# A change to a kernel

A Trainium2 kernel in raw Bass. Each change is traced through the code before it is run; then its result is given, and at the end why.

## The inputs

From the reference program:

~~~python
D_MODEL = 2048
BATCH = 1
SEQ = 256
DEPTH = 1
CHUNK = 64
N_MEM = 256
POOL_WINDOWS = (2, 4, 8, 16)
POOL_GROUPS = len(POOL_WINDOWS)
POOL_WIDTH = D_MODEL
POOL_GROUP_DIM = POOL_WIDTH // POOL_GROUPS
SSD_EXPAND = 2
SSD_INNER = SSD_EXPAND * D_MODEL
SSD_HEAD_DIM = 64
SSD_HEADS = SSD_INNER // SSD_HEAD_DIM
SSD_GROUPS = 8
SSD_STATE = 128
SSD_CONV = 4
SSD_CONV_DIM = SSD_INNER + 2 * SSD_GROUPS * SSD_STATE
N_BRANCH = 2
IN_COLS = POOL_WIDTH + SSD_INNER + SSD_CONV_DIM + SSD_HEADS + N_BRANCH * D_MODEL
X_HEADS = 4
X_HEAD_DIM = 128
X_WIDTH = X_HEADS * X_HEAD_DIM
D_FF = 5632
EPS = 1e-6
kernel_name = "hybrid_pool_ssd_macaron_sandwich_block"
~~~

The reference program's inputs, by name, type and shape:

~~~text
x: float32 [1, 256, 2048]
mem: float32 [1, 256, 2048]
ffn1_pre_g: float32 [1, 2048]
ffn1_w1: float32 [1, 2048, 5632]
ffn1_w3: float32 [1, 2048, 5632]
ffn1_w2: float32 [1, 5632, 2048]
ffn1_post_g: float32 [1, 2048]
mix_pre_g: float32 [1, 2048]
w_in: float32 [1, 2048, 16448]
b_gate: float32 [1, 4096]
pool_w: float32 [1, 4, 512, 512]
pool_scale: float32 [1, 2048]
w_pool_out: float32 [1, 2048, 2048]
conv_w: float32 [1, 4, 6144]
conv_b: float32 [1, 6144]
dt_bias: float32 [1, 64]
a_log: float32 [1, 64]
d_skip: float32 [1, 64]
ssd_norm_g: float32 [1, 4096]
w_ssd_out: float32 [1, 4096, 2048]
w_mix_out: float32 [1, 2048, 2048]
mix_post_g: float32 [1, 2048]
xattn_pre_g: float32 [1, 2048]
mem_norm_g: float32 [1, 2048]
w_q: float32 [1, 2048, 512]
w_k: float32 [1, 2048, 512]
w_v: float32 [1, 2048, 512]
w_xo: float32 [1, 512, 2048]
xattn_post_g: float32 [1, 2048]
ffn2_pre_g: float32 [1, 2048]
ffn2_w1: float32 [1, 2048, 5632]
ffn2_w3: float32 [1, 2048, 5632]
ffn2_w2: float32 [1, 5632, 2048]
ffn2_post_g: float32 [1, 2048]
~~~

## The kernel

This version passes the check below. Parts that the changes do not touch are left out, as marked.

~~~python
from contextlib import ExitStack
import concourse.bass as bass
from concourse import mybir
ALU = mybir.AluOpType
ACT = mybir.ActivationFunctionType
F32 = mybir.dt.float32
F32R = mybir.dt.float32r
BF16 = mybir.dt.bfloat16
AX = mybir.AxisListType
P = 128
RING = 4
AHEAD = 3
CK = 2
NCOL = 512
# ... lines 15 to 18 left out
X_HEADS = 4
KB = 1024
BASE = 16512
def hybrid_block(nc, x, mem, ffn1_pre_g, ffn1_w1, ffn1_w3, ffn1_w2, ffn1_post_g, mix_pre_g, w_in, b_gate,
# ... lines 23 to 26 left out
    _, S, D = x.shape
    DFF = ffn1_w1.shape[2]
    INNER = w_ssd_out.shape[1]
    CONV = conv_w.shape[2]
# ... lines 31 to 33 left out
    T = S // P
    KD = D // P
    M = NCOL // P
    NJ = D // NCOL
    NP = DFF // NCOL
    CD = KD // CK
    CF = DFF // P // CK
# ... lines 41 to 83 left out
    def first(name):
        return jobs[name][1]
    def end(name):
        return jobs[name][1] + jobs[name][2]
    def slot(name):
        return jobs[name][0] % 2
    def moved(name):
        return jobs[name][0] // 2 + 1
# ... lines 92 to 118 left out
    with ExitStack() as ctx:
# ... lines 120 to 122 left out
        wh = at("wh", 16, [P, RING, CK, NCOL], F32R)
        wl = at("wl", 32, [P, RING, CK, NCOL], F32R)
# ... lines 125 to 127 left out
        hidh = at("hidh", 96, [P, DFF // P, S], F32R)
        hidl = at("hidl", 140, [P, DFF // P, S], F32R)
# ... lines 130 to 145 left out
        bT = at("bT", 140, [P, M, S])
        cT = at("cT", 144, [P, M, S])
        bc_in = at("bc_in", 148, [P, M, S])
        x_in = at("x_in", 164, [P, M, S])
        E = at("E", 140, [P, HPG, 3 * P])
# ... lines 151 to 170 left out
        memh = at("memh", 96, [P, KD, S], F32R)
        meml = at("meml", 112, [P, KD, S], F32R)
# ... lines 173 to 175 left out
        V = at("V", 148, [P, T, NCOL])
# ... lines 177 to 188 left out
        ssq_job = stat[:, 0:8].rearrange("p (t j) -> p t j", t=T)
        ssum, sv, ss, sr, ssq_res, sr_u, sr_q = (stat[:, 8 + 2 * i:10 + 2 * i] for i in range(7))
# ... lines 191 to 196 left out
        PS_COL, NG_COL, CW_COL, CB_COL = 5 * KD, 6 * KD, 8 * KD, 8 * KD + 192
        J = ctx.enter_context(nc.psum_tensor("J", [P, 2, T, NCOL], F32))
        A = ctx.enter_context(nc.psum_tensor("A", [P, 2, T, NCOL], F32))
        def tok(s):
            return J[:, s]
# ... lines 202 to 206 left out
        def sem(name):
            return ctx.enter_context(nc.semaphore(name))
# ... lines 209 to 212 left out
        used = sem("used")
        evacuated = [sem("evacuated0"), sem("evacuated1")]
# ... lines 215 to 229 left out
        normed = sem("normed")
# ... lines 231 to 254 left out
        yn_low = sem("yn_low")
        merged = sem("merged")
        mem_loaded = sem("mem_loaded")
        mem_squares = sem("mem_squares")
        mem_normed = sem("mem_normed")
# ... lines 260 to 265 stand in the diff
        o_low = sem("o_low")
        stored = sem("stored")
        def lin(static, i, per):
            return static if i is None else i * per + static
        CONVS = ["B0", "C0", "B1", "C1", ("x", 0)]
        def panel(w, k, col):
            return w[k * CK * P:(k + 1) * CK * P, col].rearrange("(k p) n -> p k n", p=P)
        C1 = D + INNER
        C3 = C1 + CONV + HEADS
# ... lines 275 to 277 left out
        def _(sp):
            sp.dma_start(ident[:], identity).then_inc(ident_loaded, 16)
            chunk = [0]
            def load(src, i=None, per=0, view=None, top=False):
                c = chunk[0]
                r = c % RING
                if i is not None or c >= RING:
                    sp.wait_ge(low, lin(c - RING + 1, i, per))
                if top and i is not None:
                    sp.sem_inc(panels, 1)
                dst = raw[:, r] if view is None else view(r)
                sp.dma_start(dst, src).then_inc(loaded[r], 16)
# ... lines 290 to 298 left out
            def ffn(f, w1, w3, w2, first_ahead=lambda k: None):
# ... lines 300 to 309 left out
                with sp.Fori(0, NJ // 2) as i:
                    for o in range(2):
                        col = bass.ds(i * (2 * NCOL) + o * NCOL, NCOL)
# ... lines 313 to 362 left out
        def _(pool):
            def load_row(name, src, i=None):
                s = slot(name)
                pool.wait_ge(evacuated[s], lin(number(name) // 2, i, 1))
# ... lines 367 to 375 left out
            nb = CONV // P
            for n in range(2):
                pool.dma_start(rows[0:2 * nb, 1 + n, :], cw[2 * nb * n:2 * nb * (n + 1), :]).then_inc(rows_loaded, 16)
            pool.dma_start(rows[0:nb, 3, :], conv_b[0].rearrange("(b p) -> b p", p=P)).then_inc(rows_loaded, 16)
            down_rows(0, ffn1_post_g)
            pool.wait_ge(used, end(("down", 0, NJ - 1)))
# ... lines 382 to 389 left out
            def load_csb(g):
                for t in range(T):
                    pool.dma_start(csb[:, :, t, :], cs_dram[t:t + 1, bass.ds(g * HPG, HPG), :].to_broadcast([P, HPG, P])).then_inc(csb_loaded, 16)
# ... lines 393 to 400 left out
            pool.wait_ge(used, end(("ssd_out", NJ - 1)))
# ... lines 402 to 408 left out
        def _(pe):
            chunk = [0]
            def take(i=None, per=0):
                c = chunk[0]
                pe.wait_ge(high, lin(c + 1, i, per))
                pe.wait_ge(low, lin(c + 1, i, per))
                chunk[0] += 1
                return c % RING
            def claim(name, i=None, per=1):
                n = number(name)
                if n >= 2:
                    pe.wait_ge(evacuated[n % 2], lin(n // 2, i, per))
            def token_chunks(name, xh, xl, ks, last_k, i=None, per=0, before=None):
                o = tok(slot(name))
                for k in ks:
                    if before is not None:
                        before(k)
                    r = take(i, per)
                    for kk in range(CK):
                        for t in range(T):
                            a, b = xh[:, k * CK + kk, t * P:(t + 1) * P], xl[:, k * CK + kk, t * P:(t + 1) * P]
                            nc.tensor.matmul(o[:, t], b, wh[:, r, kk], start=(k == 0 and kk == 0), stop=False)
                            nc.tensor.matmul(o[:, t], a, wh[:, r, kk], start=False, stop=False)
# ... lines 432 to 437 stand in the diff
                    if before is not None:
                        before(k)
                    r = take(i, per)
                    for kk in range(CK):
                        a, b = xh[:, k * CK + kk], xl[:, k * CK + kk]
                        for m in range(M):
                            h, l = wh[:, r, kk, m * P:(m + 1) * P], wl[:, r, kk, m * P:(m + 1) * P]
                            nc.tensor.matmul(o[:, m], h, b, start=(k == 0 and kk == 0 and m % 2 == 0), stop=False,
                                             skip_group_check=True)
                            nc.tensor.matmul(o[:, m], h, a, start=False, stop=False, skip_group_check=True)
                            mm = nc.tensor.matmul(o[:, m], l, a, start=False,
                                                  stop=(k == last_k and kk == CK - 1), skip_group_check=True)
                    mm.then_inc(used, 1)
            def claim_area(k, name, i=None, per=1):
                n = use(k, name) - 1
                if n >= 1:
                    pe.wait_ge(t_moved[k], lin(n, i, per))
# ... lines 455 to 468 left out
            def pre_wait(n):
                def before(k):
# ... lines 471 to 480 left out
            def ffn(f):
                def turn_hidden(j, i=None):
                    pe.wait_ge(evacuated[slot(("up", f, 0))], lin(moved(("up", f, j)), i, 1))
                    claim_area(0, ("hidden", f, j), i)
                    turn(0, hid)
                def pair(i=None):
# ... lines 487 to 491 left out
                    before = pre_wait(n) if i is None else None
                    token_chunks(("gate", f, 0), uh, ul, range(0, 2), CD - 1, i, 2 * CD, before)
                    if i is None:
# ... lines 495 to 497 left out
                    token_chunks(("gate", f, 0), uh, ul, range(2, 3), CD - 1, i, 2 * CD, before)
                    if i is not None:
                        turn_hidden(0, i - 1)
                    token_chunks(("gate", f, 0), uh, ul, range(3, CD), CD - 1, i, 2 * CD, before)
                    if i is None and f == 0:
                        pe.wait_ge(cols_ready, 4)
                    claim(("up", f, 0), i)
                    token_chunks(("up", f, 0), uh, ul, range(CD), CD - 1, i, 2 * CD)
# ... lines 506 to 519 stand in the diff
            pe.wait_ge(first_row_loaded, 16)
            nc.tensor.transpose(J[:, 0, 0, 0:KD], rows[0:KD, 0, :], ident[0:KD, 0:KD]).then_inc(cols_ready, 1)
            turn_res(0, (1,))
            pe.wait_ge(cols_ready, 2)
            ffn(0)
            claim("pin0")
            turn_res(1, (0, 1))
            feature_chunks("pin0", uh, ul, range(0, 2), CD - 1, before=pre_wait(1))
            turn_res(1, (2, 3))
            feature_chunks("pin0", uh, ul, range(2, 7), CD - 1, before=pre_wait(1))
            pe.wait_ge(normed, 2)
            claim_area(0, "rbc")
            nc.tensor.matmul(A[:, 0, 0, 0:S], ones[:], diag[:].rearrange("p t n -> p (t n)"), start=True, stop=True).then_inc(t_ready[0], 1)
            feature_chunks("pin0", uh, ul, range(7, CD), CD - 1, before=pre_wait(1))
# ... lines 534 to 538 left out
            for k in range(KD):
                nc.tensor.matmul(o, wdh[:, k], ul[:, k], start=(k == 0), stop=False)
                nc.tensor.matmul(o, wdh[:, k], uh[:, k], start=False, stop=False)
                mm = nc.tensor.matmul(o, wdl[:, k], uh[:, k], start=False, stop=(k == KD - 1))
            mm.then_inc(used, 1)
# ... lines 544 to 548 left out
            pe.wait_ge(evacuated[slot("dt")], moved("dt"))
# ... lines 550 to 577 left out
            def cb(half, pair):
                pe.wait_ge(bc_silu, 2 * half + 2)
                claim_area(1, ("cb", 2 * half + pair))
                for q in range(2):
                    m = 2 * pair + q
                    nc.tensor.matmul(A[:, 1, q, 0:S], bT[:, m, 0:P], cT[:, m, :], start=True, stop=True)
                    mm = nc.tensor.matmul(A[:, 1, q, S:S + P], bT[:, m, P:S], cT[:, m, P:S], start=True, stop=True)
                mm.then_inc(t_ready[1], 1)
# ... lines 586 to 592 left out
            def turn_y(g0, i=None):
                pe.wait_ge(y_normed, lin(g0 + 1, i, 1))
                claim_area(0, ("yT", g0), i, 2)
                turn(0, yb)
            def group(i=None):
# ... lines 598 to 611 left out
                pe.wait_ge(xc_silu, lin(1, i, 1))
# ... lines 613 to 618 left out
                pe.wait_ge(w_ready, lin(1, i, 1))
                pe.wait_ge(xdt_ready, lin(1, i, 1))
                claim_area(1, ("Y", 0), i)
                for h in range(HPG):
# ... lines 623 to 625 left out
                    mm = nc.tensor.matmul(A[:, 1, 1, c], E[:, h, 2 * P:3 * P], Xdt[:, 1, c], start=False, stop=True)
                mm.then_inc(t_ready[1], 1)
# ... lines 628 to 669 left out
            feature_chunks("q", uh, ul, range(0, 2), CD - 1, before=pre_wait(2))
            turn_res(2, (2, 3))
            feature_chunks("q", uh, ul, range(2, CD), CD - 1, before=pre_wait(2))
            claim("v")
            token_chunks("v", memh, meml, range(0, 1), CD - 1)
            pe.wait_ge(evacuated[slot("k")], moved("k"))
            pe.wait_ge(evacuated[slot("q")], moved("q"))
            for t in range(T):
                claim_area(t, f"score{t}")
                for h in range(X_HEADS):
                    mm = nc.tensor.matmul(area(t)[:, h], qT[:, h, t * P:(t + 1) * P], kT[:, h], start=True, stop=True)
                mm.then_inc(t_ready[t], 1)
            token_chunks("v", memh, meml, range(1, 7), CD - 1)
            pe.wait_ge(probs_scaled, T)
            for mt in range(T):
                claim_area(mt, f"probT{mt}")
                for h in range(X_HEADS):
# ... lines 687 to 705 stand in the diff
                token_chunks(("xo", j), oh, ol, range(0, 1), CX - 1)
                if j == 0:
                    pe.wait_ge(evacuated[slot("attend")], moved("attend"))
                token_chunks(("xo", j), oh, ol, range(1, CX), CX - 1)
            ffn(1)
            assert chunk[0] == NCH
        @block.scalar
        def _(act):
            at_chunk = [0]
            act.dma_start(rows[0:KD, 0, :], ffn1_pre_g[0].rearrange("(b p) -> b p", p=P)).then_inc(first_row_loaded, 16)
            def advance(i=None, per=0):
                c = at_chunk[0] + AHEAD
                at_chunk[0] += 1
                if c < NCH:
                    r = c % RING
                    act.wait_ge(loaded[r], lin(16 * (c // RING + 1), i, 16 * per // RING))
                    if i is not None or c >= RING:
                        act.wait_ge(used, lin(c - RING + 1, i, per))
                    nc.scalar.activation(wh[:, r], raw[:, r], ACT.Copy).then_inc(high, 1)
            def to(n, i=None, per=0):
                assert at_chunk[0] <= n, (at_chunk[0], n)
                while at_chunk[0] < n:
                    advance(i, per)
            def done(i=None, per=0):
                act.wait_ge(used, lin(at_chunk[0], i, per))
            def first_split(r):
                act.wait_ge(loaded[r], 16)
                nc.scalar.activation(wh[:, r], raw[:, r], ACT.Copy).then_inc(high, 1)
            roots = [0]
            def root(n, i=None, ap=slice(0, T)):
                act.wait_ge(var_ready, lin(n, i, 1))
                nc.scalar.activation(ss[:, ap], sv[:, ap], ACT.Sqrt).then_inc(root_ready, 1)
            def fetch_root(n):
                nc.scalar.activation(stat[:, 28 + n:29 + n], ident[:, 0:1], ACT.Sqrt)
            def next_root(ap=slice(0, T)):
                roots[0] += 1
                root(roots[0], None, ap)
# ... lines 743 to 755 left out
            def res_square(n, t):
                if n == 0:
                    for q in range(4):
                        act.wait_ge(x_loaded[q], 16)
                else:
                    act.wait_ge(res_ready, updates_before(n + 1))
                nc.scalar.activation(F[:, t], res[:, t], ACT.Square, accum_out=ssq_res[:, t:t + 1]).then_inc(res_squares, 1)
# ... lines 763 to 776 left out
            def ffn(f):
                def silu(i=None):
                    done(i, 2 * CD)
                    if i is not None:
                        act.wait_ge(evacuated[slot(("up", f, 0))], lin(moved(("up", f, 0)), i - 1, 1))
                    if i is None:
                        act.wait_ge(normed, {0: 1, 1: 4}[f])
                    for t in range(T):
                        a = nc.scalar.activation(silu_g[:, t], tok(slot(("gate", f, 0)))[:, t], ACT.Silu, scale=sr_u[:, t:t + 1])
                    a.then_inc(evacuated[slot(("gate", f, 0))], 1)
                def hidden_high(i=None, j=0):
                    act.wait_ge(t_ready[0], lin(use(0, ("hidden", f, j)), i, 1))
                    dst = hidh[:, j * M:(j + 1) * M] if i is None else hidh[:, bass.ds(i * M, M)]
                    nc.scalar.activation(dst, area(0), ACT.Copy).then_inc(t_high[0], 1)
                c0 = first(("gate", f, 0))
                def pair(i=None):
                    if i is not None:
                        at_chunk[0] = c0
                    to(c0 + 3, i, 2 * CD)
                    if i is not None:
                        hidden_high(i - 1)
                    to(c0 + CD, i, 2 * CD)
                    silu(i)
                    to(c0 + 2 * CD, i, 2 * CD)
# ... lines 801 to 822 stand in the diff
                        to(end(("down", f, j)))
                        done()
                        job_square(("down", f, j), 3 * NJ + j, slice(j, j + 1))
            act.wait_ge(ident_loaded, 16)
            fetch_root(0)
# ... lines 828 to 830 left out
            next_root()
# ... lines 832 to 842 left out
            def pool_high(g):
                act.wait_ge(pooled_ready, g + 1)
                if g >= 1:
                    act.wait_ge(used, end(f"pw{g - 1}"))
                nc.scalar.activation(poolh[:], win_a[:], ACT.Copy).then_inc(pooled_high, 1)
# ... lines 848 to 865 left out
            def conv_silu(name, dst, n, i=None, per=0):
                act.wait_ge(conv_done, lin(CONVS.index(name) + 1, i, 1))
                nc.scalar.activation(dst, dst, ACT.Silu).then_inc(n, 1)
            pool_mixed(3)
            c0 = first(("gate_a", 0))
            with act.Fori(0, NJ) as j:
                at_chunk[0] = c0
                to(c0 + CD + 1, j, 2 * CD)
                act.wait_ge(gate_biased, j + 1)
# ... lines 875 to 880 stand in the diff
            to(end("B1") + 4)
            conv_silu("B1", bT[:], bc_silu)
            to(end("C1"))
            def finish_square(g0, i=None):
                act.wait_ge(gated, lin(g0 + 1, i, 1))
                for t in range(T):
                    sq = nc.scalar.activation(zs[:, t], yb[:, t], ACT.Square, accum_out=ssq_res[:, t:t + 1])
                sq.then_inc(y_squares, 1)
            def finish_z(g0, i=None):
                act.wait_ge(used, lin(end(("z", g0)), i, 2 * CD))
                if i is not None or g0 >= 1:
                    act.wait_ge(root_ready, lin(g_root + g0, i, 1))
                for t in range(T):
                    a = nc.scalar.activation(zs[:, t], tok(slot(("z", 0)))[:, t], ACT.Silu, scale=sr_u[:, t:t + 1])
                a.then_inc(evacuated[slot(("z", 0))], 1)
            def finish_y(g0, i=None):
                act.wait_ge(t_ready[0], lin(use(0, ("yT", g0)), i, 2))
                for m in range(M):
                    if i is None:
                        dst, sc = yn[:, g0 * M + m], cols[:, NG_COL + g0 * M + m:NG_COL + g0 * M + m + 1]
                    else:
                        dst = yn[:, bass.ds(i * M + (g0 * M + m), 1)].rearrange("p a n -> p (a n)")
# ... lines 903 to 906 left out
            def group(i=None):
# ... lines 908 to 910 left out
                if i is not None:
                    finish_z(0, i - 1)
                to(c0 + 2, i, per)
                if i is not None:
                    finish_square(0, i - 1)
                to(c0 + 3, i, per)
                if i is not None:
                    root(g_root + 1, i - 1)
                else:
                    to(c0 + 4)
                    conv_silu("C1", cT[:], bc_silu)
# ... lines 922 to 928 stand in the diff
                conv_silu(("x", 0), xc[:], xc_silu, i)
                to(c0 + CD + 6, i, per)
                act.wait_ge(t_ready[0], lin(use(0, ("xT", 0)), i, 2))
                if i is not None:
                    act.wait_ge(gated, i)
                nc.scalar.activation(X[:], A[:, 0], ACT.Copy).then_inc(t_moved[0], 1)
                to(c0 + 2 * CD, i, per)
            group()
            with act.Fori(1, GROUPS) as g:
                group(g)
            c0 = first(("gate_b", 0))
            at_chunk[0] = c0
# ... lines 941 to 948 left out
            def yn_split(b):
                act.wait_ge(t_moved[0], use(0, ("yT", GROUPS - 1)))
                nc.scalar.activation(ynh[:, b * M:(b + 1) * M], yn[:, b * M:(b + 1) * M], ACT.Copy).then_inc(yn_high, 1)
# ... lines 952 to 960 left out
            for j in range(NJ):
# ... lines 962 to 964 left out
                nc.scalar.activation(uh[:, j * M:(j + 1) * M], area(0), ACT.Copy).then_inc(t_high[0], 1)
            to(first(("mix_out", 0)) + 4)
            act.wait_ge(mem_loaded, 16)
            for t in range(T):
                if t >= 1:
                    act.wait_ge(mem_squares, t)
                nc.scalar.activation(mem_junk[:], memx[:, t], ACT.Square, accum_out=ssq_res[:, t:t + 1]).then_inc(mem_squares, 1)
                to(at_chunk[0] + 1)
            next_root()
            for j in range(NJ):
                to(end(("mix_out", j)))
                done()
                job_square(("mix_out", j), NJ + j, col=slice(j, j + 1))
                marks = {0: ((1, 3, 0), (1, 6, 1)), 1: ((2, 1, 2), (2, 4, 3))}.get(j, ())
                for jj, k, q in marks:
# ... lines 980 to 990 stand in the diff
            to(end("k"))
            done()
            nc.scalar.activation(kT[:], feat(slot("k")), ACT.Copy).then_inc(evacuated[slot("k")], 1)
# ... lines 994 to 999 stand in the diff
            to(first("v") + 2)
            for t in range(T):
                act.wait_ge(max_ready, t + 1)
                for h in range(X_HEADS):
                    n = t * X_HEADS + h
                    e = nc.scalar.activation(prob[:, t, h], area(t)[:, h], ACT.Exp, bias=smax[:, 1, n:n + 1], scale=sr_q[:, t:t + 1],
                                             accum_out=smax[:, 2, n:n + 1])
                e.then_inc(probs, 1)
                advance()
            to(first("v") + 7)
            for mt in range(T):
# ... lines 1011 to 1019 stand in the diff
            for j in range(NJ):
                if j == 0:
                    to(end(("xo", 0)) - 1)
                    fetch_root(3)
                to(end(("xo", j)))
                done()
                job_square(("xo", j), 2 * NJ + j, col=slice(j, j + 1))
            next_root()
            pre_norm_behind(3)
            ffn(1)
            next_root()
        @block.vector
        def _(dve):
            at_chunk = [0]
            steps = [0]
            loop = [None, 0]
            def link(ins):
                steps[0] += 1
                ins.then_inc(step, 1)
                dve.wait_ge(step, lin(steps[0], *loop))
            def advance(i=None, per=0):
                c = at_chunk[0] + AHEAD
                at_chunk[0] += 1
                if c < NCH:
                    r = c % RING
                    dve.wait_ge(high, lin(c + 1, i, per))
                    nc.vector.tensor_tensor(wl[:, r], raw[:, r], wh[:, r].bitcast(F32), ALU.subtract).then_inc(low, 1)
            def to(n, i=None, per=0):
                assert at_chunk[0] <= n, (at_chunk[0], n)
                while at_chunk[0] < n:
                    advance(i, per)
            def done(i=None, per=0):
                dve.wait_ge(used, lin(at_chunk[0], i, per))
            def first_split(r):
                dve.wait_ge(high, r + 1)
                nc.vector.tensor_tensor(wl[:, r], raw[:, r], wh[:, r].bitcast(F32), ALU.subtract).then_inc(low, 1)
            roots = [0]
            def inv_root(total, n_elem, ap=slice(0, T)):
                roots[0] += 1
                nc.vector.tensor_scalar(sv[:, ap], total, 1.0 / n_elem, EPS, ALU.mult, ALU.add).then_inc(var_ready, 1)
                dve.wait_ge(root_ready, roots[0])
                link(nc.vector.reciprocal(sr[:, ap], ss[:, ap]))
            def row_wait(name, i=None):
                dve.wait_ge(row_loaded[slot(name)], lin(16 * row_count(name), i, 16))
            def gained(name, n, i=None, col=None, last=None):
                dve.wait_ge(job_squares, n)
                if last is not None:
                    post_var(last)
                gain_product(name, i, col)
            def gain_product(name, i, col):
                row_wait(name, i)
                nc.vector.tensor_tensor(F[:, :, col], tok(slot(name)),
                                        row_bc[:, slot(name)].unsqueeze(1).to_broadcast([P, T, NCOL]),
                                        ALU.mult).then_inc(evacuated[slot(name)], 1)
            def post_var(factor):
                link(nc.vector.tensor_reduce(ssum, ssq_job, AX.X, ALU.add))
                f = factor ** -2
                nc.vector.tensor_scalar(sv, ssum, f / D, f * EPS, ALU.mult, ALU.add).then_inc(var_ready, 1)
            def update(n, t, c):
                nc.vector.scalar_tensor_tensor(out=res[:, t, c], in0=F[:, t, c], scalar=sr[:, t:t + 1], in1=res[:, t, c],
                                               op0=ALU.mult, op1=ALU.add).then_inc(res_ready, 1)
            def post_norm(n, last_name, pause=lambda: None, between=lambda q: None):
                if n != 3:
                    dve.wait_ge(evacuated[slot(last_name)], moved(last_name))
# ... lines 1084 to 1087 left out
                if UPDATES[n] == NJ * T:
                    for q in range(NJ):
                        if n == 3 and q == NJ - 1:
                            gain_product(last_name, None, slice(q * NCOL, (q + 1) * NCOL))
                            dve.wait_ge(evacuated[slot(last_name)], moved(last_name))
# ... lines 1093 to 1111 left out
            def pre_root(n):
                dve.wait_ge(res_squares, squares_before(n) + T)
                roots[0] += 1
                nc.vector.tensor_scalar(sv, ssq_res, 1.0 / D, EPS, ALU.mult, ALU.add).then_inc(var_ready, 1)
                dve.wait_ge(root_ready, roots[0])
            def pre_norm_behind(n, first_splits=lambda r: None):
# ... lines 1118 to 1131 left out
                if n != 1:
                    nc.vector.reciprocal(sr_u, ss).then_inc(normed, 1)
                else:
# ... lines 1135 to 1137 left out
                    d.then_inc(normed, 1)
            def ffn(f):
                c0 = first(("gate", f, 0))
                g, u = ("gate", f, 0), ("up", f, 0)
                def hidden_low(i=None, j=0):
                    dve.wait_ge(t_high[0], lin(high_use(0, ("hidden", f, j)), i, 1))
                    sl = slice(j * M, (j + 1) * M) if i is None else bass.ds(i * M, M)
                    nc.vector.tensor_tensor(hidl[:, sl], area(0), hidh[:, sl].bitcast(F32), ALU.subtract).then_inc(t_moved[0], 1)
                def pair(i=None):
                    if i is not None:
                        at_chunk[0] = c0
                    to(c0 + 3, i, 2 * CD)
                    if i is not None:
                        hidden_low(i - 1)
                    to(c0 + 2 * CD, i, 2 * CD)
                    done(i, 2 * CD)
                    dve.wait_ge(evacuated[slot(g)], lin(moved(g), i, 1))
                    for t in range(T):
                        h = nc.vector.scalar_tensor_tensor(out=hid[:, t], in0=tok(slot(u))[:, t], scalar=sr_u[:, t:t + 1],
                                                           in1=silu_g[:, t], op0=ALU.mult, op1=ALU.mult)
                    h.then_inc(evacuated[slot(u)], 1)
# ... lines 1159 to 1173 stand in the diff
                        to(end(("down", f, j)))
                        gained(("down", f, j), 3 * NJ + j + 1, col=slice(j * NCOL, (j + 1) * NCOL),
                               last=0.5 if j == NJ - 1 else None)
            dve.wait_ge(cols_ready, 1)
            nc.vector.tensor_copy(cols[:, 0:KD], J[:, 0, 0, 0:KD]).then_inc(cols_ready, 1)
            pre_norm_behind(0, first_split)
# ... lines 1180 to 1183 left out
            post_norm(1, ("down", 0, NJ - 1), between=lambda q: pre_low(1, q))
            pre_norm_behind(1)
            def pool_window(g):
                done()
                nc.vector.tensor_tensor(pool_x[:], feat(slot(f"pin{g}")), rbc[:].unsqueeze(1).to_broadcast([P, M, S]),
                                        ALU.mult).then_inc(evacuated[slot(f"pin{g}")], 1)
                dve.wait_ge(evacuated[slot(f"pin{g}")], moved(f"pin{g}"))
# ... lines 1191 to 1194 left out
                for n in range(g + 1):
                    dst = (win_a, win_b)[n % 2]
                    sh = 1 << n
# ... lines 1198 to 1200 left out
                    if n == 1:
                        advance()
                link(nc.vector.tensor_tensor(win_b[:], src[:], invc[:, g].unsqueeze(1).to_broadcast([P, M, S]), ALU.mult))
# ... lines 1204 to 1207 left out
            def pool_mixed(g):
                to(end(f"pw{g}"))
                dve.wait_ge(pw_high, g + 1)
                for m in range(M):
                    c = PS_COL + g * M + m
                    l = nc.vector.scalar_tensor_tensor(out=mixl[:, g * M + m], in0=feat(slot(f"pw{g}"))[:, m],
# ... lines 1214 to 1232 stand in the diff
                                                           in1=dst[:, m, sh:S], op0=ALU.mult, op1=ALU.add)
                    if sh < TAPS - 1:
# ... lines 1235 to 1242 stand in the diff
            to(end("pin0"))
            dve.wait_ge(t_moved[0], use(0, "rbc"))
            dve.wait_ge(mix_loaded, 64)
            pool_window(0)
            to(end("dt"))
            done()
            nc.vector.tensor_tensor(dt_rows[:], J[0:HEADS, slot("dt"), 0, 0:S], rbc[0:HEADS], ALU.mult).then_inc(evacuated[slot("dt")], 1)
# ... lines 1250 to 1269 left out
            nc.vector.scalar_tensor_tensor(out=av, in0=dtv, scalar=-1.0, in1=small[:, EA].unsqueeze(1).to_broadcast([P, T, HEADS]),
                                           op0=ALU.mult, op1=ALU.mult).then_inc(a_ready, 1)
# ... lines 1272 to 1286 left out
            to(end("pw1") + 3)
            pool_low(2)
            to(end("pin3"))
            pool_window(3)
            pool_mixed(2)
# ... lines 1292 to 1298 stand in the diff
                at_chunk[0] = c0
                loop[0] = j
                loop[1] = 0
                to(c0 + CD, j, 2 * CD)
                done(j, 2 * CD)
                row_wait(("gate_a", 0), j)
                for t in range(T):
                    b = nc.vector.scalar_tensor_tensor(out=sig_a[:, t], in0=tok(slot(("gate_a", 0)))[:, t], scalar=sr_u[:, t:t + 1],
                                                       in1=row_bc[:, slot(("gate_a", 0))], op0=ALU.mult, op1=ALU.add)
                b.then_inc(gate_biased, 1)
                dve.wait_ge(gate_biased, j + 1)
                dve.sem_inc(evacuated[slot(("gate_a", 0))], 1)
                to(c0 + 2 * CD, j, 2 * CD)
                done(j, 2 * CD)
                dve.wait_ge(gate_ready, j + 1)
                nc.vector.tensor_tensor(F[:, :, bass.ds(j * NCOL, NCOL)], tok(slot(("pool_out", 0))), sig_a[:],
                                        ALU.mult).then_inc(merged, 1)
                dve.wait_ge(merged, j + 1)
# ... lines 1317 to 1322 stand in the diff
                dve.wait_ge(t_ready[1], use(1, ("cb", 2 * half + pair)))
                for q in range(2):
                    g = 4 * half + 2 * pair + q
                    nc.vector.tensor_tensor(cbm[:, g, 0:P], A[:, 1, q, 0:P], tri[:], ALU.mult)
                    nc.vector.tensor_copy(cbm[:, g, P:2 * P], A[:, 1, q, P:2 * P])
                    l = nc.vector.tensor_tensor(cbm[:, g, 2 * P:3 * P], A[:, 1, q, 2 * P:3 * P], tri[:], ALU.mult)
# ... lines 1329 to 1338 left out
            def finish_gate(g0, i=None):
                dve.wait_ge(t_ready[1], lin(use(1, ("Y", g0)), i, 1))
                nc.vector.tensor_tensor(yb[:], A[:, 1], yb[:], ALU.add).then_inc(t_moved[1], 1)
                dve.wait_ge(t_moved[1], lin(use(1, ("Y", g0)), i, 1))
                dve.wait_ge(evacuated[slot(("z", 0))], lin(moved(("z", g0)), i, 1))
                nc.vector.tensor_tensor(yb[:], yb[:], zs[:], ALU.mult).then_inc(gated, 1)
            def finish_var(g0, i=None):
                dve.wait_ge(y_squares, lin(g0 + 1, i, 1))
                nc.vector.tensor_scalar(sv, ssq_res, 1.0 / WG, EPS, ALU.mult, ALU.add).then_inc(var_ready, 1)
            def finish_scale(g0, i=None):
                dve.wait_ge(root_ready, lin(g_root + g0 + 1, i, 1))
# ... lines 1350 to 1357 left out
            def group(i=None):
# ... lines 1359 to 1363 left out
                if i is None:
                    dve.wait_ge(used, c0)
# ... lines 1366 to 1381 left out
                dve.wait_ge(csb_loaded, lin(16 * T, i, 16 * T))
# ... lines 1383 to 1392 left out
                dve.wait_ge(exp_ready, lin(1, i, 1))
                c = cbm[:, 0:1] if i is None else cbm[:, bass.ds(i, 1)]
                nc.vector.tensor_tensor(E[:], E[:], c.to_broadcast([P, HPG, 3 * P]), ALU.mult).then_inc(w_ready, 1)
                to(c0 + CD + 6, i, per)
                dve.wait_ge(t_moved[0], lin(use(0, ("xT", 0)), i, 2))
                dt_sl = slice(0, HPG) if i is None else bass.ds(i * HPG, HPG)
                nc.vector.tensor_tensor(heads(Xdt[:]), heads(X[:]), small[:, DTV:DTV + T, dt_sl].unsqueeze(3).to_broadcast([P, T, HPG, HEAD_DIM]),
                                        ALU.mult).then_inc(xdt_ready, 1)
# ... lines 1401 to 1423 left out
            for j in range(NJ):
# ... lines 1425 to 1433 left out
                dve.sem_inc(evacuated[slot(name)], 1)
# ... lines 1435 to 1442 left out
            for j in range(NJ):
# ... lines 1444 to 1452 left out
                nc.vector.tensor_tensor(sg, tok(slot(name)), sg, ALU.mult).then_inc(evacuated[slot(name)], 1)
                dve.wait_ge(evacuated[slot(name)], moved(name))
# ... lines 1455 to 1460 left out
            for t in range(T):
                nc.vector.tensor_scalar(memx[:, t], memx[:, t], sr[:, t:t + 1], None, ALU.mult).then_inc(mem_normed, 1)
            for j in range(NJ):
                to(end(("mix_out", j)))
                gained(("mix_out", j), NJ + j + 1, col=slice(j * NCOL, (j + 1) * NCOL), last=1.0 if j == NJ - 1 else None)
                for jj, k, q in {0: ((1, 3, 0), (1, 6, 1)), 1: ((2, 1, 2), (2, 4, 3))}.get(j, ()):
# ... lines 1467 to 1481 stand in the diff
                n = slice(t * X_HEADS, (t + 1) * X_HEADS)
                dve.wait_ge(t_ready[t], use(t, f"score{t}"))
                link(nc.vector.tensor_reduce(smax[:, 0, n], area(t), AX.X, ALU.max))
                nc.vector.tensor_scalar(smax[:, 1, n], smax[:, 0, n], sr_q[:, t:t + 1], -1.0, ALU.mult, ALU.mult).then_inc(max_ready, 1)
            for t in range(T):
                advance()
                advance()
                n = slice(t * X_HEADS, (t + 1) * X_HEADS)
                dve.wait_ge(probs, t + 1)
                dve.sem_inc(t_moved[t], 1)
                link(nc.vector.reciprocal(smax[:, 3, n], smax[:, 2, n]))
                nc.vector.tensor_tensor(prob[:, t], prob[:, t], smax[:, 3, n].unsqueeze(2).to_broadcast([P, X_HEADS, S]),
                                        ALU.mult).then_inc(probs_scaled, 1)
            to(end("v"))
            for b in range(2):
# ... lines 1497 to 1499 left out
                o.then_inc((o_low, evacuated[slot("attend")])[b], 1)
# ... lines 1501 to 1506 left out
            dve.wait_ge(evacuated[slot(("xo", NJ - 2))], moved(("xo", NJ - 2)))
# ... lines 1508 to 1538 left out
~~~

## The check

Each version is built for the chip and then run in the instruction-level simulator with its race detector on. The run must end, and the outputs must be finite and agree with the reference within bounds. A version can fail by a data race, a semaphore race, a deadlock, NaN or inf, wrong values, a read of memory that it has not written, or a refusal by the build. The simulator fills memory that was never written with NaN and refuses most reads of bytes that still belong to an earlier tile.

## Change 1, to the kernel above

~~~diff
--- before.py
+++ after.py
@@ -260,6 +260,7 @@
         max_ready = sem("max_ready")
         probs = sem("probs")
         probs_scaled = sem("probs_scaled")
+        v_half = sem("v_half")
         v_moved = sem("v_moved")
         attended = sem("attended")
         o_high = sem("o_high")
@@ -432,6 +433,16 @@
                             mm = nc.tensor.matmul(o[:, t], a, wl[:, r, kk], start=False,
                                                   stop=(k == last_k and kk == CK - 1))
                     mm.then_inc(used, 1)
+            def last_by_half(name, xh, xl, k, half):
+                o = tok(slot(name))
+                r = take()
+                for t in range(T):
+                    for kk in range(CK):
+                        a, b = xh[:, k * CK + kk, t * P:(t + 1) * P], xl[:, k * CK + kk, t * P:(t + 1) * P]
+                        nc.tensor.matmul(o[:, t], b, wh[:, r, kk], start=False, stop=False)
+                        nc.tensor.matmul(o[:, t], a, wh[:, r, kk], start=False, stop=False)
+                        mm = nc.tensor.matmul(o[:, t], a, wl[:, r, kk], start=False, stop=(kk == CK - 1))
+                    mm.then_inc(half if t == 0 else used, 1)
             def feature_chunks(name, xh, xl, ks, last_k, i=None, per=0, before=None):
                 o = feat(slot(name))
                 for k in ks:
@@ -506,14 +517,20 @@
                 pair()
                 with pe.Fori(1, NP) as j:
                     pair(j)
-                turn_hidden(NP - 1)
-                with pe.Fori(0, NJ // 2) as i:
+                def down_pair(i=None):
                     chunk[0] = first(("down", f, 0))
                     for o in range(2):
-                        claim(("down", f, o), i)
-                        token_chunks(("down", f, o), hidh, hidl, range(CF - 2), CF - 1, i, 2 * CF)
+                        name = ("down", f, o)
+                        claim(name, i)
+                        token_chunks(name, hidh, hidl, range(2), CF - 1, i, 2 * CF)
+                        if i is None and o == 0:
+                            turn_hidden(NP - 1)
+                        token_chunks(name, hidh, hidl, range(2, CF - 2), CF - 1, i, 2 * CF)
                         pe.wait_ge(t_moved[0], use(0, ("hidden", f, NP - 1)))
-                        token_chunks(("down", f, o), hidh, hidl, range(CF - 2, CF), CF - 1, i, 2 * CF)
+                        token_chunks(name, hidh, hidl, range(CF - 2, CF), CF - 1, i, 2 * CF)
+                down_pair()
+                with pe.Fori(1, NJ // 2) as i:
+                    down_pair(i)
                 chunk[0] = end(("down", f, NJ - 1))
             pe.wait_ge(ident_loaded, 16)
             turn_res(0, (0,))
@@ -687,19 +704,17 @@
                     for t in range(T):
                         tr = nc.tensor.transpose(area(mt)[:, h, t * P:(t + 1) * P], prob[:, t, h, mt * P:(mt + 1) * P], ident[:])
                 tr.then_inc(t_ready[mt], 1)
-            token_chunks("v", memh, meml, range(7, CD), CD - 1)
+            last_by_half("v", memh, meml, CD - 1, v_half)
             claim("attend")
-            pe.wait_ge(v_moved, 1)
             for mt in range(T):
                 pe.wait_ge(t_moved[mt], use(mt, f"probT{mt}"))
-            for h in range(X_HEADS):
-                if h == X_HEADS // 2:
-                    pe.wait_ge(evacuated[slot("v")], moved("v"))
-                for mt in range(T):
+            for mt in range(T):
+                pe.wait_ge(v_moved, mt + 1)
+                for h in range(X_HEADS):
                     mm = nc.tensor.matmul(feat(slot("attend"))[:, h], V[:, mt, h * P:(h + 1) * P], probT[:, mt, h],
-                                          start=(mt == 0), stop=(mt == T - 1), skip_group_check=True)
-                if h % 2 == 1:
-                    mm.then_inc(attended, 1)
+                                          start=(mt == 0 and h % 2 == 0), stop=(mt == T - 1), skip_group_check=True)
+                    if mt == T - 1 and h % 2 == 1:
+                        mm.then_inc(attended, 1)
             pe.wait_ge(o_low, 1)
             for j in range(NJ):
                 claim(("xo", j))
@@ -801,22 +816,28 @@
                 pair()
                 with act.Fori(1, NP) as j:
                     pair(j)
-                at_chunk[0] = first(("down", f, 0))
+                d0 = first(("down", f, 0))
+                at_chunk[0] = d0
+                to(d0 + 2)
                 hidden_high(None, NP - 1)
                 fetch_root(1 + f)
-                d0 = first(("down", f, 0))
                 if f == 0:
-                    with act.Fori(0, NJ // 2) as i:
-                        at_chunk[0] = d0
+                    def down_pair(i=None):
+                        if i is not None:
+                            at_chunk[0] = d0
                         for o in range(2):
                             to(d0 + (o + 1) * CF, i, 2 * CF)
                             done(i, 2 * CF)
                             before = names[number(("down", f, o)) - 1]
-                            act.wait_ge(evacuated[slot(before)], i + moved(before))
+                            act.wait_ge(evacuated[slot(before)], lin(moved(before), i, 1))
                             for t in range(T):
+                                col = slice(o, o + 1) if i is None else bass.ds(i * 2 + o, 1)
                                 sq = nc.scalar.activation(A[:, 1, t], tok(slot(("down", f, o)))[:, t], ACT.Square,
-                                                          accum_out=ssq_job[:, t, bass.ds(i * 2 + o, 1)])
+                                                          accum_out=ssq_job[:, t, col])
                             sq.then_inc(job_squares, 1)
+                    down_pair()
+                    with act.Fori(1, NJ // 2) as i:
+                        down_pair(i)
                     at_chunk[0] = end(("down", f, NJ - 1))
                 else:
                     for j in range(NJ):
@@ -875,6 +896,7 @@
                 nc.scalar.activation(sig_a[:], sig_a[:], ACT.Sigmoid).then_inc(gate_ready, 1)
                 to(c0 + 2 * CD, j, 2 * CD)
             at_chunk[0] = first("C0")
+            to(first("C0") + 5)
             conv_silu("B0", bT[:], bc_silu)
             to(end("C0") + 4)
             conv_silu("C0", cT[:], bc_silu)
@@ -922,7 +944,7 @@
                 to(c0 + 7, i, per)
                 if i is not None:
                     finish_y(0, i - 1)
-                to(c0 + CD, i, per)
+                to(c0 + CD + (1 if i is None else 0), i, per)
                 act.wait_ge(seg_ready, lin(1, i, 1))
                 nc.scalar.activation(E[:], E[:], ACT.Exp).then_inc(exp_ready, 1)
                 to(c0 + CD + 4, i, per)
@@ -980,11 +1002,6 @@
                     to(first(("mix_out", jj)) + k)
                     split_area(0, ("mem", q), G_COL["mem"] + q * M, memh[:, q * M:(q + 1) * M])
             next_root()
-            advance()
-            for t in range(T):
-                advance()
-                res_square(2, t)
-            next_root()
             to(first("k") + 7)
             pre_high(2, 0)
             pre_high(2, 1)
@@ -994,6 +1011,10 @@
             to(end("k") + 2)
             pre_high(2, 2)
             pre_high(2, 3)
+            for t in range(T):
+                to(end("k") + 4 + 2 * t)
+                res_square(2, t)
+            next_root()
             to(end("q"))
             done()
             nc.scalar.activation(qT[:], feat(slot("q")), ACT.Copy).then_inc(evacuated[slot("q")], 1)
@@ -1011,9 +1032,12 @@
                 act.wait_ge(t_ready[mt], use(mt, f"probT{mt}"))
                 nc.scalar.activation(probT[:, mt], area(mt), ACT.Copy).then_inc(t_moved[mt], 1)
             to(end("v"))
+            act.wait_ge(v_half, 1)
+            nc.scalar.activation(V[:, 0], tok(slot("v"))[:, 0], ACT.Copy).then_inc(v_moved, 1)
             done()
-            nc.scalar.activation(V[:, :, 0:2 * P], tok(slot("v"))[:, :, 0:2 * P], ACT.Copy).then_inc(v_moved, 1)
-            nc.scalar.activation(V[:, :, 2 * P:], tok(slot("v"))[:, :, 2 * P:], ACT.Copy).then_inc(evacuated[slot("v")], 1)
+            nc.scalar.activation(V[:, 1], tok(slot("v"))[:, 1], ACT.Copy).then_inc(v_moved, 1)
+            act.wait_ge(v_moved, T)
+            act.sem_inc(evacuated[slot("v")], 1)
             for b in range(2):
                 act.wait_ge(attended, b + 1)
                 nc.scalar.activation(oh[:, 2 * b:2 * b + 2], feat(slot("attend"))[:, 2 * b:2 * b + 2], ACT.Copy).then_inc(o_high, 1)
@@ -1159,15 +1183,21 @@
                 pair()
                 with dve.Fori(1, NP) as j:
                     pair(j)
-                at_chunk[0] = first(("down", f, 0))
+                d0 = first(("down", f, 0))
+                at_chunk[0] = d0
+                to(d0 + 2)
                 hidden_low(None, NP - 1)
-                d0 = first(("down", f, 0))
                 if f == 0:
-                    with dve.Fori(0, NJ // 2) as i:
-                        at_chunk[0] = d0
+                    def down_pair(i=None):
+                        if i is not None:
+                            at_chunk[0] = d0
                         for o in range(2):
                             to(d0 + (o + 1) * CF, i, 2 * CF)
-                            gained(("down", f, o), i * 2 + (o + 1), i, bass.ds(i * (2 * NCOL) + o * NCOL, NCOL))
+                            col = slice(o * NCOL, (o + 1) * NCOL) if i is None else bass.ds(i * (2 * NCOL) + o * NCOL, NCOL)
+                            gained(("down", f, o), lin(o + 1, i, 2), i, col)
+                    down_pair()
+                    with dve.Fori(1, NJ // 2) as i:
+                        down_pair(i)
                     at_chunk[0] = end(("down", f, NJ - 1))
                 else:
                     for j in range(NJ):
@@ -1214,19 +1244,22 @@
                                                        scalar=cols[:, c:c + 1], in1=mixh[:, g * M + m].bitcast(F32),
                                                        op0=ALU.mult, op1=ALU.subtract)
                 l.then_inc(evacuated[slot(f"pw{g}")], 1)
-            def conv(name, dst, blk, i=None, per=0, blk_per=0, pause=True):
+            def conv_in(name, i=None, per=0):
                 done(i, per)
-                nb = CONV // P
-                o = x_in if blk_per else bc_in
+                o = bc_in if i is None and isinstance(name, str) else x_in
                 nc.vector.tensor_tensor(o[:], feat(slot(name)), rbc[:].unsqueeze(1).to_broadcast([P, M, S]),
                                         ALU.mult).then_inc(evacuated[slot(name)], 1)
                 dve.wait_ge(evacuated[slot(name)], lin(moved(name), i, 1))
+            def conv_taps(name, dst, blk, i=None, per=0, blk_per=0):
+                nb = CONV // P
+                o = x_in if blk_per else bc_in
                 def col(tap, m):
                     c = CW_COL + tap * nb + blk + m if tap is not None else CB_COL + blk + m
                     return cols[:, c:c + 1] if i is None else cols[:, bass.ds(i * blk_per + c, 1)]
                 for m in range(M):
                     l = nc.vector.tensor_scalar(dst[:, m], o[:, m], col(TAPS - 1, m), col(None, m), ALU.mult, ALU.add)
                 link(l)
+                advance(i, per)
                 for sh in range(1, TAPS):
                     for m in range(M):
                         l = nc.vector.scalar_tensor_tensor(out=dst[:, m, sh:S], in0=o[:, m, 0:S - sh], scalar=col(TAPS - 1 - sh, m),
@@ -1235,8 +1268,12 @@
                         link(l)
                     else:
                         l.then_inc(conv_done, 1)
-                    if pause:
+                    if sh == 2:
                         advance(i, per)
+            def conv(name, dst, blk, i=None, per=0, blk_per=0):
+                conv_in(name, i, per)
+                advance(i, per)
+                conv_taps(name, dst, blk, i, per, blk_per)
             to(first("pin0") + 5)
             dve.wait_ge(t_ready[0], use(0, "rbc"))
             nc.vector.tensor_copy(rbc[:], A[:, 0, 0, 0:S]).then_inc(t_moved[0], 1)
@@ -1292,7 +1329,7 @@
             to(end("pw2") + 3)
             pool_low(3)
             to(end("B0"))
-            conv("B0", bT, INNER // P, pause=False)
+            conv_in("B0")
             pool_mixed(3)
             c0 = first(("gate_a", 0))
             with dve.Fori(0, NJ) as j:
@@ -1317,6 +1354,7 @@
                 dve.sem_inc(evacuated[slot(("pool_out", 0))], 1)
             loop[0] = None
             at_chunk[0] = first("C0")
+            conv_taps("B0", bT, INNER // P)
             to(end("C0"))
             conv("C0", cT, INNER // P + GROUPS)
             def cb_masked(half, pair):
@@ -1467,15 +1505,16 @@
                     to(first(("mix_out", jj)) + k)
                     low_area(0, ("mem", q), G_COL["mem"] + q * M, memh[:, q * M:(q + 1) * M], meml[:, q * M:(q + 1) * M])
             post_norm(2, ("mix_out", NJ - 1), pause=advance)
-            pre_root(2)
-            link(nc.vector.reciprocal(sr_u, ss))
-            nc.vector.tensor_scalar(sr_q, sr_u, float(P) ** -0.5, None, ALU.mult).then_inc(normed, 1)
             to(first("k") + 7)
             pre_low(2, 0)
             pre_low(2, 1)
             to(end("k") + 2)
             pre_low(2, 2)
             pre_low(2, 3)
+            to(end("k") + 6)
+            pre_root(2)
+            link(nc.vector.reciprocal(sr_u, ss))
+            nc.vector.tensor_scalar(sr_q, sr_u, float(P) ** -0.5, None, ALU.mult).then_inc(normed, 1)
             to(first("v") + 1)
             dve.wait_ge(normed, 3)
             for t in range(T):
~~~

### Trace

1. Hunks in order.
- New semaphore `v_half`.
- PE `last_by_half`: the last chunk of "v", t outer, using `v_half` and `used`.
- PE `down_pair`: first trip peeled, with `turn_hidden(NP - 1)` placed after two chunks.
- PE attend: mt outer, new `start` rule, waits `v_moved` 1 then 2.
- ACT ffn: `to(d0 + 2)` before `hidden_high`, first down pair peeled.
- ACT: `to(first("C0") + 5)` before the B0 silu; one extra chunk in the first SSD group.
- ACT: `res_square(2, t)` and its root move from before k into q.
- ACT: V copied by token half.
- DVE: ffn peeled the same way; `conv` split into `conv_in` and `conv_taps`, with the B0 taps after the gate_a loop; `pre_root(2)` moved into q.

2. Constants: KD = 16, CD = 8, CF = 5632/128/2 = 22, NP = 11, NJ = 4, M = 4, T = 2, RING = 4, AHEAD = 3. A chunk covers 2 blocks and a hidden turn 4.

3. Does `last_by_half` finish V? Chunks run as range(0,1), range(1,7), then k = 7, eight in all, one `take()` each. All matmuls have `start=False`, so they add to the banks opened at k = 0. The t = 0 tile has both kk done when `mm.then_inc(half ...)` fires; `used` rises after t = 1, so the ring slot is held until its last reader. Matmuls complete in program order, as the Trainium skill's TensorE page states, so each increment covers its tile.

4. Does ACT collide with PE at that point? `tok(s)[:, 0]` is [P, 512] fp32, exactly one 2 KiB bank; PE then writes `o[:, 1]`, the next bank. ACT reads bank 0 after `v_half` 1 and bank 1 after `done()`, meaning `used` ≥ end("v"). Its preceding `to(end("v"))` asks at most `used` ≥ first v + 7, met by chunks 0 to 6, which PE runs before the last one. No cycle.

5. Attend trips. For mt = 0, PE waits `v_moved` 1, after V[:, 0]; for mt = 1 it waits 2, after V[:, 1]. Both increments are ACT's, in queue order. `feat` puts h = 0, 1 in one bank and 2, 3 in the next (S = 256). Could a start wipe a partial sum? At mt = 0, h = 0 clears bank 0; h = 1 finds its bits clear and overwrites; h = 2 clears bank 1; h = 3 overwrites. At mt = 1 no start occurs and all four add. This is the idiom of the PSUM page in the Trainium skill, disjoint columns included. The sums hold.

6. `attended` rises at mt = 1, h = 1 and at h = 3. ACT then reads pair b; for b = 0 PE is in the other bank. PE no longer waits for `evacuated[v]` here, but `claim(("xo", 0))` reuses that slot and waits for its count; ACT does `wait_ge(v_moved, T)` before `sem_inc`. Closed by the claim.

7. Peeled down, PE. Down 0 chunks 0 and 1 read blocks 0 to 3, hidden 0, moved long before: earlier `claim_area` calls had waited for it. Then `turn_hidden(10)`; its `claim_area` waits for hidden 9. Chunks 2 to 19 read blocks 4 to 39, hidden 1 to 9. The last two wait `use(0, ("hidden", f, NP - 1))`. No block is read early.

8. Can ACT's `to(d0 + 2)` deadlock? It prepares chunks d0+3 and d0+4 and waits `used` up to d0+1, so PE must finish down chunk 0. Its low part was made before, as `pair` ends with chunks through d0+2. The claim needs the last silu, already issued by ACT. The loader of d0+4 needs `low` ≥ d0+1, met. DVE needs highs d0+4 and d0+5, from these two advances, and its `hid` product precedes them. PE then turns, and ACT and DVE drain area 0. The chain advances.

9. Peeled trip values. With i None, `lin(moved(before), None, 1)` is the old value at i = 0; col is `slice(o, o+1)`; `gained` waits o + 1. With i = 1, the only remaining trip, `at_chunk` returns to d0 and offsets are 44 chunks, divisible by 4, so ring slots agree. `job_squares` is lin(o+1, 1, 2), that is 3 and 4. For f = 1 the unrolled branch simply starts from d0+2. Nothing shifts.

10. Conv B0. `conv_in` fills `bc_in` (148 to 152 KiB) and frees the slot before `pool_mixed(3)`; the taps read it after the loop. Does a buffer of the loop lie on 148 to 152? `sig_a` is placed in left-out lines, so that cannot be settled here. `bT` at 140 and `cT` at 144 do not overlap it, and `bc_in` is next written by `conv("C0")`, later on the same queue. `mixh` and `mixl` for groups 0 to 2 already held data across the `bc_in` write of the old order.

11. Deadlock around C0? ACT's `to(first("C0") + 5)` makes chunks C0+3 to C0+7 and waits `used` up to C0+4. That needs PE's chunk C0+3, whose low part is the first advance inside `conv_taps`. That advance needs high C0+4, ACT's first of the five. The second needs ACT's second, which waits `used` C0+1. SP's load of C0+7 needs `low` C0+4, given by the first advance. `conv_done` follows without needing ACT's silu. Without the added ACT line this would lock; with it, it does not.

12. Other convs: three advances as before, now all ahead of `conv_done`. C0: DVE needs end+3 to end+5; ACT's `to(end("C0") + 4)` has made end+6. B1 alike. C1: ACT reaches c0 + 4 before its silu, making c0+6. x: ACT reaches c0 + CD + 4 first, making c0+CD+6. The order of `seg_ready` and the x conv on DVE is left out; the advance count is unchanged. ACT's one extra chunk waits for x's own eight chunks on PE, ahead of the exp. `o` selection: strings take `bc_in`, the tuple takes `x_in`, consistent for a nonzero `blk_per`.

13. Moved `res_square(2)`. It waits `res_ready` for all updates, so F's readers in `post_norm(2)` are done. ACT's `to(end("k") + 6)` waits `used` up to end k + 5, PE's q chunks 0 to 4; DVE's `to(end("k") + 2)` gives lows through end k + 4. DVE's `to(end("k") + 6)` needs high end k + 9, made by ACT before its second square. Then `pre_root(2)` gets both squares, raises `var_ready`, and ACT roots. No cycle.

14. Is `sr_q` or `sr_u` read earlier now? `qT` is a plain copy; `sr_q` is read after `wait_ge(normed, 3)` on DVE and after `max_ready` on ACT. `ssq_res` held the memory squares, whose scale was consumed before `post_norm(2)`. Root order is unchanged: post norm, then this one. Whether F shares bytes with `kT` is in left-out lines.

15. Weighing: no printed line gives a fault. The riskiest new access is the attend accumulation with h outermost removed, closed by `start=(mt == 0 and h % 2 == 0)`; next is `bc_in` living through the gate loop, which printed addresses do not contradict. A pass is the forecast, with some doubt for unseen addresses and the group's order on DVE.

Verdict before the run: it passes the check (chance of passing: 80 in 100).

### Result

The version passed the check. It also gave the right result on a Trainium2 chip.

## Why change 1 passed

A near version deadlocked:

~~~text
DeadlockException: Deadlock detected!
simulate(): machine quiescent with 12 timeline(s) still parked — deadlock:
  Core 0: ACT waits for DVE, DVE waits for ACT.
  The program has branches, so an instruction said to be still to come may never run.
  Core 0: ACT is stuck at I-13043 (Activation, kernel.py:752): var_ready (Sem130) is 13 and must be >= 14. DVE I-15496 (TensorScalarPtr, kernel.py:1139) would add 1, but comes 1 instruction after I-15494, where DVE is stuck; 3 more instructions would add to it.
[cut]
~~~

From that version to this one:

~~~diff
--- before.py
+++ after.py
@@ -1512,5 +1512,5 @@
             pre_low(2, 2)
             pre_low(2, 3)
-            to(end("k") + 7)
+            to(end("k") + 6)
             pre_root(2)
             link(nc.vector.reciprocal(sr_u, ss))
~~~

The place with no slack is the move of the last root before attention into "q". ACT runs `to(end("k") + 4 + 2 * t)` before each `res_square(2, t)`. For t = 1 its last advance has c = end("k") + 5 + 3 = end("k") + 8, so `high` reaches end("k") + 9. ACT then squares and enters `next_root()`, which waits for `var_ready` and prepares no further chunk.

DVE's `to(end("k") + 6)` ends on the same chunk and waits `high` ≥ end("k") + 9, which is met. `pre_root(2)` then gets both squares, raises `var_ready` and frees ACT.

The near version had `to(end("k") + 7)`. Its extra advance waits `high` ≥ end("k") + 10, a chunk ACT prepares only in `to(end("q"))`, after the root. The message fits: ACT is stuck with `var_ready` at 13, needing 14, and the DVE instruction that would add 1, I-15496, lies beyond I-15494, where DVE is stuck. The part of the message shown does not name DVE's semaphore, only that DVE waits for ACT; both squares come before ACT's root in its queue, so the wait that is left is the one on `high`.

The deciding rule comes from the code: before `pre_root(2)` DVE may ask for no chunk beyond those ACT splits before its root. The kernel before this change had that root ahead of "k", with three ACT advances between the post-norm's root and the second square.

The trace in hindsight. Step 13 decided it: "needs high end k + 9, made by ACT before its second square" recounts correctly and is exactly the margin that the near version overstepped by one. The counts in steps 8, 9, 11 and 12 also recount.

The run settles, for the simulator, the doubts left in steps 10, 12 and 14: `bc_in` surviving the gate loop, the order of `seg_ready` against the x conv, and F's bytes against `kT`. Those steps rested on left-out lines; so did the claim in step 12 that the extra chunk waits for x's own eight. The separate run on the chip gave the right result as well.

To carry over. When a norm's root is moved among streamed weight chunks that two engines split in turn, compare the last chunk each engine asks for before the mutual wait: the second splitter may not ask for one that the first prepares only after that wait.
